# A change to a kernel

A Trainium2 kernel in Tile. Each change is traced through the code before it is run; then its result is given, and at the end why.

## The reference

~~~python
import jax, jax.numpy as jnp
from jax import lax
import numpy as np
D_MODEL = 1024
BATCH = 1
SEQ = 1024
DEPTH = 2
N_A = DEPTH // 2
N_B = DEPTH - N_A
CHUNK = 64
LEFT_CHUNKS = 8
BAND = (LEFT_CHUNKS + 1) * CHUNK
PAD = LEFT_CHUNKS * CHUNK
D_RNN = D_MODEL
LRU_BLOCKS = 8
LRU_BW = D_RNN // LRU_BLOCKS
CONV_W = 4
LRU_C = 8.0
N_HEADS = 16
HEAD_DIM = D_MODEL // N_HEADS
MAX_REL = 2 * CHUNK
MIN_REL = -(CHUNK - 1)
NREL = MAX_REL - MIN_REL + 1
D_FF = 4 * D_MODEL
EPS = 1e-6
kernel_name = 'yoco_rglru_chunk_relbias_hybrid'
def rmsnorm(x, g):
    xf = x.astype(jnp.float32)
    y = xf * lax.rsqrt(jnp.mean(xf * xf, axis=-1, keepdims=True) + EPS)
    return (y * g.astype(jnp.float32)).astype(x.dtype)
def causal_depthwise_conv(x, w, b):
    s = x.shape[1]
    xp = jnp.pad(x, ((0, 0), (CONV_W - 1, 0), (0, 0)))
    out = b + xp[:, 0:s] * w[0]
    for k in range(1, CONV_W):
        out = out + xp[:, k:k + s] * w[k]
    return out
def rg_lru(x, w_gate, b_gate, lam):
    bsz, s, _ = x.shape
    xf = x.astype(jnp.float32)
    xb = xf.reshape(bsz, s, LRU_BLOCKS, LRU_BW)
    g = jnp.einsum('bsnd,nde->bsne', xb, w_gate.astype(jnp.float32)) + b_gate.astype(jnp.float32)
    r = jax.nn.sigmoid(g[..., :LRU_BW]).reshape(bsz, s, D_RNN)
    i = jax.nn.sigmoid(g[..., LRU_BW:]).reshape(bsz, s, D_RNN)
    log_a = -LRU_C * r * jax.nn.softplus(-lam.astype(jnp.float32))
    a = jnp.exp(log_a)
    b = jnp.sqrt(-jnp.expm1(2.0 * log_a)) * (i * xf)
    def combine(left, right):
        a1, b1 = left
        a2, b2 = right
        return a1 * a2, a2 * b1 + b2
    _, h = lax.associative_scan(combine, (a, b), axis=1)
    return h.astype(x.dtype)
def recurrent_block(x, w_in, conv_w, conv_b, w_gate, b_gate, lam, w_out):
    u = x @ w_in
    gate, rec = u[..., :D_RNN], u[..., D_RNN:]
    rec = causal_depthwise_conv(rec, conv_w, conv_b)
    h = rg_lru(rec, w_gate, b_gate, lam)
    return (jax.nn.gelu(gate) * h) @ w_out
def shared_kv(x, kv_norm, w_kv, k_norm):
    bsz, s, _ = x.shape
    h = rmsnorm(x, kv_norm)
    kv = (h @ w_kv).reshape(bsz, s, 2, N_HEADS, HEAD_DIM)
    k = rmsnorm(kv[:, :, 0], k_norm)
    v = kv[:, :, 1]
    k = jnp.pad(k.transpose(0, 2, 1, 3), ((0, 0), (0, 0), (PAD, 0), (0, 0)))
    v = jnp.pad(v.transpose(0, 2, 1, 3), ((0, 0), (0, 0), (PAD, 0), (0, 0)))
    return k, v
def chunk_band_attention(q, k_pad, v_pad, rel_bias):
    bsz, s = q.shape[:2]
    nc = s // CHUNK
    qc = q.reshape(bsz, nc, CHUNK, N_HEADS, HEAD_DIM).transpose(1, 0, 3, 2, 4)
    qi = jnp.arange(CHUNK)[:, None]
    kj = jnp.arange(BAND)[None, :]
    dist = qi + PAD - kj
    idx = jnp.clip(dist, MIN_REL, MAX_REL) - MIN_REL
    bias = rel_bias.astype(jnp.float32)[:, idx]
    scale = HEAD_DIM ** -0.5
    def one_chunk(args):
        c, qb = args
        kb = lax.dynamic_slice_in_dim(k_pad, c * CHUNK, BAND, axis=2)
        vb = lax.dynamic_slice_in_dim(v_pad, c * CHUNK, BAND, axis=2)
        sc = jnp.einsum('bhqd,bhkd->bhqk', qb, kb).astype(jnp.float32) * scale + bias
        valid = (c * CHUNK - PAD + jnp.arange(BAND)) >= 0
        sc = jnp.where(valid, sc, -jnp.inf)
        p = jax.nn.softmax(sc, axis=-1).astype(vb.dtype)
        return jnp.einsum('bhqk,bhkd->bhqd', p, vb)
    o = lax.map(one_chunk, (jnp.arange(nc), qc))
    return o.transpose(1, 0, 3, 2, 4).reshape(bsz, s, N_HEADS * HEAD_DIM)
def sqrelu_mlp(x, w_up, w_down):
    return jnp.square(jax.nn.relu(x @ w_up)) @ w_down
def setup_inputs(seed: int = 0) -> dict:
    key = jax.random.key(seed)
    ks = jax.random.split(key, 24)
    f32 = jnp.float32
    def nrm(k, shape, fan_in):
        return jax.random.normal(k, shape, f32) * (fan_in ** -0.5)
    def gain(k, shape):
        return 1.0 + 0.05 * jax.random.normal(k, shape, f32)
    x = jax.random.normal(ks[0], (BATCH, SEQ, D_MODEL), f32)
    a_norm = gain(ks[1], (N_A, D_MODEL))
    a_w_in = nrm(ks[2], (N_A, D_MODEL, 2 * D_RNN), D_MODEL)
    a_conv_w = nrm(ks[3], (N_A, CONV_W, D_RNN), CONV_W)
    a_conv_b = 0.01 * jax.random.normal(ks[4], (N_A, D_RNN), f32)
    a_w_gate = nrm(ks[5], (N_A, LRU_BLOCKS, LRU_BW, 2 * LRU_BW), LRU_BW)
    a_b_gate = 0.01 * jax.random.normal(ks[6], (N_A, LRU_BLOCKS, 2 * LRU_BW), f32)
    u = jax.random.uniform(ks[7], (N_A, D_RNN), f32, 0.9, 0.999)
    base = u ** (1.0 / LRU_C)
    a_lambda = jnp.log(base) - jnp.log1p(-base)
    a_w_out = nrm(ks[8], (N_A, D_RNN, D_MODEL), D_RNN)
    kv_norm = gain(ks[9], (D_MODEL,))
    w_kv = nrm(ks[10], (D_MODEL, 2 * N_HEADS * HEAD_DIM), D_MODEL)
    k_norm = gain(ks[11], (HEAD_DIM,))
    b_norm = gain(ks[12], (N_B, D_MODEL))
    b_w_q = nrm(ks[13], (N_B, D_MODEL, N_HEADS * HEAD_DIM), D_MODEL)
    b_q_norm = gain(ks[14], (N_B, HEAD_DIM))
    b_rel_bias = 0.1 * jax.random.normal(ks[15], (N_B, N_HEADS, NREL), f32)
    b_w_o = nrm(ks[16], (N_B, N_HEADS * HEAD_DIM, D_MODEL), N_HEADS * HEAD_DIM)
    mlp_norm = gain(ks[17], (DEPTH, D_MODEL))
    w_up = nrm(ks[18], (DEPTH, D_MODEL, D_FF), D_MODEL)
    w_down = nrm(ks[19], (DEPTH, D_FF, D_MODEL), D_FF)
    return {'x': x, 'a_norm': a_norm, 'a_w_in': a_w_in, 'a_conv_w': a_conv_w,
            'a_conv_b': a_conv_b, 'a_w_gate': a_w_gate, 'a_b_gate': a_b_gate,
            'a_lambda': a_lambda, 'a_w_out': a_w_out, 'kv_norm': kv_norm, 'w_kv': w_kv,
            'k_norm': k_norm, 'b_norm': b_norm, 'b_w_q': b_w_q, 'b_q_norm': b_q_norm,
            'b_rel_bias': b_rel_bias, 'b_w_o': b_w_o, 'mlp_norm': mlp_norm,
            'w_up': w_up, 'w_down': w_down}
def reference(x, a_norm, a_w_in, a_conv_w, a_conv_b, a_w_gate, a_b_gate, a_lambda,
              a_w_out, kv_norm, w_kv, k_norm, b_norm, b_w_q, b_q_norm, b_rel_bias,
              b_w_o, mlp_norm, w_up, w_down):
    bsz, s, _ = x.shape
    h = x
    k_pad = None
    v_pad = None
    for l in range(DEPTH):
        if l < N_A:
            h = h + recurrent_block(rmsnorm(h, a_norm[l]), a_w_in[l], a_conv_w[l], a_conv_b[l],
                                    a_w_gate[l], a_b_gate[l], a_lambda[l], a_w_out[l])
        else:
            if l == N_A:
                k_pad, v_pad = shared_kv(h, kv_norm, w_kv, k_norm)
            j = l - N_A
            q = (rmsnorm(h, b_norm[j]) @ b_w_q[j]).reshape(bsz, s, N_HEADS, HEAD_DIM)
            q = rmsnorm(q, b_q_norm[j])
            o = chunk_band_attention(q, k_pad, v_pad, b_rel_bias[j])
            h = h + o @ b_w_o[j]
        h = h + sqrelu_mlp(rmsnorm(h, mlp_norm[l]), w_up[l], w_down[l])
    return h
_drawn_inputs = setup_inputs
def setup_inputs(seed=0):
    import zlib
    import numpy as np
    out = dict(_drawn_inputs(seed))
    spreads = {}
    factors = {'a_b_gate': 8.0,
     'kv_norm': 5.237,
     'k_norm': 8.0,
     'b_norm': 8.0,
     'b_q_norm': 8.0,
     'b_rel_bias': 8.0}
    for name, (base, spread) in spreads.items():
        noise = np.random.default_rng([zlib.crc32(name.encode()), seed]).standard_normal(out[name].shape)
        drawn = base * np.exp(spread * noise) if base else spread * noise
        out[name] = __import__('jax').numpy.asarray(drawn.astype(out[name].dtype))
    for name, factor in factors.items():
        out[name] = (out[name] * factor).astype(out[name].dtype)
    return out
~~~

## The kernel

This version passes the check below. Lines that stand in the diff are not repeated here, as marked.

~~~python
from contextlib import ExitStack
import concourse.bass as bass
import concourse.tile as tile
from concourse import mybir
from concourse._compat import with_exitstack
from concourse.masks import make_identity
F32 = mybir.dt.float32
F32R = mybir.dt.float32r
AF = mybir.ActivationFunctionType
ALU = mybir.AluOpType
P = 128
T = 1024
D = 1024
NF = 8
H2 = 512
# ... lines 16 to 22 stand in the diff
NVEC = 13
@with_exitstack
def tile_yoco_rglru_chunk_attention(
    ctx: ExitStack,
    tc: tile.TileContext,
    xT: bass.AP,
    w_in: bass.AP,
    w_gate: bass.AP,
    w_out: bass.AP,
    w_kv: bass.AP,
    w_q: bass.AP,
    w_o: bass.AP,
    w_up: bass.AP,
    w_down: bass.AP,
    vecs: bass.AP,
    hnorm: bass.AP,
    relb: bass.AP,
    outT: bass.AP,
):
    nc = tc.nc
# ... lines 43 to 55 stand in the diff
    def gf(s="g"):
# ... lines 57 to 72 stand in the diff
    pool.memset(eps, EPS)
    bdiag = cp.tile([P, P], F32R, name="bdiag")
    pool.memset(bdiag.bitcast(F32), 0.0)
    pool.memset(bdiag.bitcast(F32)[0:64, 0:64], 1.0)
# ... lines 77 to 87 stand in the diff
            pool.tensor_tensor(raw, raw, gain.unsqueeze(2).broadcast_to([P, NF, P]), ALU.mult)
# ... lines 89 to 100 stand in the diff
            pe.matmul(ps, lhsT=wl[:, k0 + k, :], rhs=xh, start=False, stop=k == n - 1)
    def split(src, gain=None):
        h = gr("h")
        l = gr("l")
        if gain is None:
            act.activation(h, src, AF.Copy)
            dve.tensor_tensor(l, src, h.bitcast(F32), ALU.subtract)
        else:
# ... lines 109 to 130 stand in the diff
            r = gf("rneg")
            act.activation(r, s, AF.Ln, scale=1.0 / D, bias=eps)
# ... lines 133 to 149 stand in the diff
    sp8 = cp.tile([P, NF], F32, name="sp8")
    e0 = cp.tile([P, NF], F32, name="e0")
    e1 = cp.tile([P, NF], F32, name="e1")
    e2 = cp.tile([P, NF], F32, name="e2")
    dve.tensor_scalar(e0, lam, -1.0, None, ALU.mult)
    dve.tensor_tensor(e1, e0, lam, ALU.max)
    act.activation(e1, e1, AF.Exp, scale=-1.0)
    dve.tensor_scalar(e2, e1, 2.0, None, ALU.add)
    dve.reciprocal(e2, e2)
    dve.tensor_tensor(e1, e1, e2, ALU.mult)
    dve.tensor_tensor(e2, e1, e1, ALU.mult)
    dve.tensor_scalar(sps, e2, 1.0 / 19, 1.0 / 17, ALU.mult, ALU.add)
    for m in (15, 13, 11, 9, 7, 5, 3, 1):
        dve.tensor_tensor(sps, sps, e2, ALU.mult)
        dve.tensor_scalar(sps, sps, 1.0 / m, None, ALU.add)
    dve.scalar_tensor_tensor(sps, sps, 2.0, e1, ALU.mult, ALU.mult)
    dve.scalar_tensor_tensor(sps, e0, 0.0, sps, ALU.max, ALU.add)
# ... lines 167 to 184 stand in the diff
            act.activation(
                ct, rec[h][:, 0:H2], AF.Identity,
                scale=vec[:, V_CW, n : n + 1], bias=vec[:, V_CB, n : n + 1],
            )
            for k in range(1, 4):
                dve.scalar_tensor_tensor(
                    ct, rec[h][:, k : k + H2], vec[:, V_CW + k, n : n + 1], ct, ALU.mult, ALU.add
                )
# ... lines 193 to 221 stand in the diff
            dve.scalar_tensor_tensor(q, q, 4.0, r[h], ALU.subtract, ALU.mult)
# ... lines 223 to 302 stand in the diff
                order += [(j, h) for h in range(2) for j in range(4, 8)]
            else:
                order = [(j, h) for j in range(NF) for h in range(2)]
# ... lines 306 to 500 stand in the diff
def _layout(inp):
    import numpy as np
    f = {k: np.asarray(v) for k, v in inp.items()}
    def blocks(w):
        nb = w.shape[1] // P
        return w.reshape(NF, P, nb, P).transpose(2, 1, 0, 3)
    a = {}
    a["xT"] = f["x"][0].T.reshape(NF, P, T)
    a["w_in"] = blocks(f["a_w_in"][0])
    a["w_gate"] = f["a_w_gate"][0].transpose(1, 0, 2)
    a["w_out"] = blocks(f["a_w_out"][0])
    a["w_kv"] = blocks(f["w_kv"])
    a["w_q"] = blocks(f["b_w_q"][0])
    a["w_o"] = blocks(f["b_w_o"][0])
    a["w_up"] = np.stack([blocks(f["w_up"][l]) for l in range(2)])
    a["w_down"] = np.stack(
        [
            f["w_down"][l].reshape(8, 4, P, 4, 2, P).transpose(0, 3, 2, 4, 1, 5).reshape(32, P, NF, P)
            for l in range(2)
        ]
    )
    rows = [f["a_norm"][0]] + [f["a_conv_w"][0][k] for k in range(4)] + [f["a_conv_b"][0]]
    rows += [f["a_b_gate"][0][:, :P].reshape(-1), f["a_b_gate"][0][:, P:].reshape(-1), f["a_lambda"][0]]
    rows += [f["kv_norm"], f["b_norm"][0], f["mlp_norm"][0], f["mlp_norm"][1]]
    a["vecs"] = np.stack([r.reshape(NF, P) for r in rows]).transpose(2, 0, 1)
    a["hnorm"] = np.stack([np.concatenate([g, g]) for g in (f["b_q_norm"][0], f["k_norm"])], axis=1)
    dist = np.arange(P)[:, None] + 512 - np.arange(640)[None, :]
    a["relb"] = f["b_rel_bias"][0][:, np.clip(dist, -63, 128) + 63]
    return {k: np.ascontiguousarray(a[k]) for k in _NAMES}
def kernel(**inputs):
    import numpy as np
    import concourse.bacc as bacc
    from concourse.bass_utils import run_bass_kernel_spmd
    nc = bacc.Bacc("TRN2", target_bir_lowering=False, num_devices=1)
    lay = _layout(inputs)
    arrays, args = {}, []
    for name in _NAMES:
        a = lay[name]
        arrays[f"in_{name}"] = a
        args.append(
            nc.dram_tensor(f"in_{name}", a.shape, mybir.dt.from_np(a.dtype), kind="ExternalInput").ap()
        )
    args.append(nc.dram_tensor("out_0", (NF, P, T), F32, kind="ExternalOutput").ap())
    with tile.TileContext(nc) as tc:
        tile_yoco_rglru_chunk_attention(tc, *args)
    r = run_bass_kernel_spmd(nc, [arrays], core_ids=[0])
    got = r.results[0]["out_0"]
    return np.ascontiguousarray(got.reshape(D, T).T).reshape(1, T, D)
~~~

## The check

Each version is built for the chip and then run in the instruction-level simulator with its race detector on. The run must end, and the outputs must be finite and agree with the reference within bounds. A version can fail by a data race, a semaphore race, a deadlock, NaN or inf, wrong values, a read of memory that it has not written, or a refusal by the build. The simulator fills memory that was never written with NaN and refuses most reads of bytes that still belong to an earlier tile. Tile gives a tile its slot at its first write; tiles of one tag take their slots in the order in which the code first writes them, while other ready work may be reordered; a deadlock over slots is found when the kernel is built.

## Change 1, to the kernel above

~~~diff
--- before.py
+++ after.py
@@ -16,7 +16,10 @@
 NH = 16
 HD = 64
 EPS = 1e-6
-NG = 66
+NG = 74
+NS = 7
+LAG = 3
+JP = 4
 NCHUNK = 8
 MASK = 1e30
 V_AN, V_CW, V_CB, V_BR, V_BI, V_LAM, V_KVN, V_BN, V_MN = 0, 1, 5, 6, 7, 8, 9, 10, 11
@@ -43,13 +46,14 @@
     act, dve, pool, pe = nc.scalar, nc.vector, nc.gpsimd, nc.tensor
     cp = ctx.enter_context(tc.tile_pool(name="cp", bufs=1))
     gp = ctx.enter_context(tc.tile_pool(name="gp", bufs=NG))
-    sp = ctx.enter_context(tc.tile_pool(name="sp", bufs=8))
+    sp = ctx.enter_context(tc.tile_pool(name="sp", bufs=NS))
     wp = ctx.enter_context(tc.tile_pool(name="wp", bufs=3))
-    tp = ctx.enter_context(tc.tile_pool(name="tp", bufs=8))
-    ps1 = ctx.enter_context(tc.tile_pool(name="ps1", bufs=4, space=bass.MemoryType.PSUM))
+    tp = ctx.enter_context(tc.tile_pool(name="tp", bufs=12))
+    ps1 = ctx.enter_context(tc.tile_pool(name="ps1", bufs=1, space=bass.MemoryType.PSUM))
     ps2 = ctx.enter_context(tc.tile_pool(name="ps2", bufs=2, space=bass.MemoryType.PSUM))
     dp = ctx.enter_context(tc.tile_pool(name="dp", bufs=1, space=bass.MemoryType.DRAM))
     cnt = [0]
+    ring = [0]
     def nm(s):
         cnt[0] += 1
         return f"{s}_{cnt[0]}"
@@ -57,16 +61,19 @@
         return gp.tile([P, H2], F32, tag="g", name=nm(s))
     def gr(s="r"):
         return gp.tile([P, H2], F32R, tag="g", name=nm(s))
-    def sf(w=640):
-        return sp.tile([P, w], F32, tag="s", name=nm("s"))
+    def sf(w=H2, s="s"):
+        return sp.tile([P, w], F32, tag="s", name=nm(s))
     def tiny():
         return tp.tile([P, 1], F32, tag="t", name=nm("t"))
-    def bank():
-        return ps1.tile([P, H2], F32, tag="ps", name=nm("ps"))
+    def bank(tag=None):
+        if tag is None:
+            tag = ("pj", "tp", "po", "tp")[ring[0] % 4]
+            ring[0] += 1
+        return ps1.tile([P, H2], F32, tag=tag, name=nm(tag), bufs=2 if tag == "tp" else 1)
+    def hs(h):
+        return slice(h * H2, (h + 1) * H2)
     vec = cp.tile([P, NVEC, NF], F32, name="vec")
-    act.dma_start(vec, vecs)
     hn = cp.tile([P, 2], F32, name="hn")
-    act.dma_start(hn, hnorm)
     ones = cp.tile([P, P], F32, name="ones")
     pool.memset(ones, 1.0)
     eps = cp.tile([P, 1], F32, name="eps")
@@ -77,11 +84,34 @@
     pool.memset(bdiag.bitcast(F32)[64:128, 64:128], 1.0)
     ident = cp.tile([P, P], F32, name="ident")
     make_identity(nc, ident)
-    gq = cp.tile([P, 1], F32, name="gq")
-    dve.tensor_scalar(gq, hn[:, 0:1], 0.125, None, ALU.mult)
-    gk = cp.tile([P, 1], F32, name="gk")
-    dve.tensor_scalar(gk, hn[:, 1:2], -1.0, None, ALU.mult)
-    def load_w(src, gain=None):
+    g_kv, g_q = vec[:, V_KVN, :], vec[:, V_BN, :]
+    wlist = [(w_in[NF], None, pool)]
+    for n in range(1, NF):
+        wlist.append((w_in[NF + n], None, pool))
+        if n >= LAG:
+            wlist.append((w_in[n - LAG], None, pool))
+    wlist += [(w_in[n], None, pool) for n in range(NF - LAG, NF)]
+    wlist += [(w_out[j], None, dve) for j in range(NF)]
+    def mlp_weights(layer):
+        for c in range(NCHUNK):
+            for m in range(4):
+                wlist.append((w_up[layer, c * 4 + m], None, dve))
+            for m in range(4):
+                wlist.append((w_down[layer, c * 4 + m], None, dve))
+    mlp_weights(0)
+    for t in range(NF):
+        wlist += [(w_q[t], g_q, dve), (w_kv[t], g_kv, dve), (w_kv[NF + t], g_kv, dve)]
+    wlist += [(w_o[j], None, dve) for j in range(JP)]
+    wlist.append((w_o[:, :, NF - 1, :].rearrange("j p m -> p j m"), None, dve))
+    wlist += [(w_o[j], None, dve) for j in range(JP, NF)]
+    mlp_weights(1)
+    ready = []
+    fetched = [0]
+    def fetch():
+        if fetched[0] == len(wlist):
+            return
+        src, gain, eng = wlist[fetched[0]]
+        fetched[0] += 1
         raw = wp.tile([P, NF, P], F32, tag="raw", name=nm("raw"), bufs=2)
         nc.sync.dma_start(raw, src)
         if gain is not None:
@@ -89,12 +119,16 @@
         wh = wp.tile([P, NF, P], F32R, tag="wh", name=nm("wh"))
         act.activation(wh, raw, AF.Copy)
         wl = wp.tile([P, NF, P], F32R, tag="wl", name=nm("wl"))
-        dve.tensor_tensor(wl, raw, wh.bitcast(F32), ALU.subtract)
-        return wh, wl
-    def mm3(ps, w, k0, xs, half):
+        eng.tensor_tensor(wl, raw, wh.bitcast(F32), ALU.subtract)
+        ready.append((wh, wl))
+    def next_w():
+        while len(ready) < 2 and fetched[0] < len(wlist):
+            fetch()
+        return ready.pop(0)
+    def mm3(ps, w, k0, xs, half, span=None):
         wh, wl = w
         n = len(xs)
-        for k in range(n):
+        for k in range(n) if span is None else span:
             xh, xl = xs[k][half]
             pe.matmul(ps, lhsT=wh[:, k0 + k, :], rhs=xh, start=k == 0, stop=False)
             pe.matmul(ps, lhsT=wh[:, k0 + k, :], rhs=xl, start=False, stop=False)
@@ -109,22 +143,24 @@
             act.activation(h, src, AF.Copy, scale=gain)
             dve.scalar_tensor_tensor(l, src, gain, h.bitcast(F32), ALU.mult, ALU.subtract)
         return h, l
+    def lnexp():
+        tc.keep_in_program_order(act.preload_act_table_set("natural_log_exp_and_others"))
     def newton(r, ssum, n):
-        t = sf(H2)
+        t = sf()
         dve.scalar_tensor_tensor(t, r, 0.5 / n, r, ALU.mult, ALU.mult)
         dve.scalar_tensor_tensor(t, ssum, n * EPS, t, ALU.add, ALU.mult)
         dve.scalar_tensor_tensor(r, t, 1.5, r, ALU.subtract, ALU.mult)
     class Norm:
         def __init__(self):
             self.acc = [None, None]
-        def add(self, half, x):
+        def add(self, half, x, eng=dve):
             if self.acc[half] is None:
                 self.acc[half] = gf("acc")
                 act.activation(self.acc[half], x, AF.Square)
             else:
-                q = sf(H2)
+                q = sf()
                 act.activation(q, x, AF.Square)
-                dve.tensor_tensor(self.acc[half], self.acc[half], q, ALU.add)
+                eng.tensor_tensor(self.acc[half], self.acc[half], q, ALU.add)
         def rneg(self, half):
             s = bank()
             pe.matmul(s, lhsT=ones, rhs=self.acc[half], start=True, stop=True)
@@ -133,17 +169,30 @@
             act.activation(r, r, AF.Exp, scale=-0.5)
             newton(r, s, D)
             return r
-    def hs(h):
-        return slice(h * H2, (h + 1) * H2)
+    lnexp()
     n1 = Norm()
     X = [[None, None] for _ in range(NF)]
+    xin = [[None, None] for _ in range(NF)]
     for h in range(2):
         for k in range(NF):
             xt = gf("x")
-            act.dma_start(xt, xT[k, :, hs(h)])
+            nc.sync.dma_start(xt, xT[k, :, hs(h)])
+            xin[k][h] = xt
+            if h == 0 and k == 0:
+                nc.sync.dma_start(vec, vecs)
+                fetch()
+            if h == 0 and k == 5:
+                nc.sync.dma_start(hn, hnorm)
             X[k][h] = split(xt, vec[:, V_AN, k : k + 1])
-            n1.add(h, xt)
-    R = [n1.rneg(h) for h in range(2)]
+    R = []
+    for h in range(2):
+        for k in range(NF):
+            n1.add(h, xin[k][h], pool if h else dve)
+        R.append(n1.rneg(h))
+    gq = cp.tile([P, 1], F32, name="gq")
+    gk = cp.tile([P, 1], F32, name="gk")
+    dve.tensor_scalar(gq, hn[:, 0:1], 0.125, None, ALU.mult)
+    dve.tensor_scalar(gk, hn[:, 1:2], -1.0, None, ALU.mult)
     lam = vec[:, V_LAM, :]
     sps = cp.tile([P, NF], F32, name="sps")
     sp4 = cp.tile([P, NF], F32, name="sp4")
@@ -167,18 +216,26 @@
     dve.tensor_scalar(sp4, sps, 4.0, None, ALU.mult)
     dve.tensor_scalar(sp8, sps, -8.0, None, ALU.mult)
     def rec_proj(n):
-        w = load_w(w_in[NF + n])
+        w = next_w()
         rec = []
         for h in range(2):
             ps = bank()
             mm3(ps, w, 0, X, h)
-            rt = gp.tile([P, H2 + 3], F32, tag="g", name=nm("rec"))
+            rt = sf(H2 + 3, "rec")
             if h == 0:
                 dve.memset(rt[:, 0:3], 0.0)
             else:
                 dve.tensor_copy(rt[:, 0:3], rec[0][:, H2 : H2 + 3])
             dve.scalar_tensor_tensor(rt[:, 3:], ps, -1.0, R[h], ALU.mult, ALU.mult)
             rec.append(rt)
+        graw = wp.tile([P, 2, P], F32, tag="graw", name=nm("graw"), bufs=1)
+        nc.sync.dma_start(graw, w_gate[:, n, :].rearrange("p (a b) -> p a b", a=2))
+        gh = wp.tile([P, 2, P], F32R, tag="gh", name=nm("gh"), bufs=2)
+        act.activation(gh, graw, AF.Copy)
+        gl = wp.tile([P, 2, P], F32R, tag="gl", name=nm("gl"), bufs=2)
+        pool.tensor_tensor(gl, graw, gh.bitcast(F32), ALU.subtract)
+        return rec, (gh, gl)
+    def conv(n, rec):
         c, cs = [], []
         for h in range(2):
             ct = gf("c")
@@ -193,29 +250,27 @@
             c.append(ct)
             cs.append(split(ct))
         return c, cs
-    def lru(n, c, cs):
-        graw = wp.tile([P, 2, P], F32, tag="graw", name=nm("graw"), bufs=2)
-        nc.sync.dma_start(graw, w_gate[:, n, :].rearrange("p (a b) -> p a b", a=2))
-        gh = wp.tile([P, 2, P], F32R, tag="gh", name=nm("gh"), bufs=2)
-        act.activation(gh, graw, AF.Copy)
-        gl = wp.tile([P, 2, P], F32R, tag="gl", name=nm("gl"), bufs=2)
-        dve.tensor_tensor(gl, graw, gh.bitcast(F32), ALU.subtract)
-        r, i, t, u = [], [], [], []
-        for h in range(2):
-            for e, dst, vb in ((0, r, V_BR), (1, i, V_BI)):
-                ps = bank()
-                mm3(ps, (gh, gl), e, [cs], h)
+    def gates(n, gw, c, cs):
+        r, i, t = [], [], []
+        for e, dst, vb in ((0, r, V_BR), (1, i, V_BI)):
+            ps = ps2.tile([P, 2 * H2], F32, tag="sc", name=nm("sc"))
+            for h in range(2):
+                mm3(ps[:, hs(h)], gw, e, [cs], h)
+            for h in range(2):
                 s = gf("sig")
-                act.activation(s, ps, AF.Sigmoid, bias=vec[:, vb, n : n + 1])
+                act.activation(s, ps[:, hs(h)], AF.Sigmoid, bias=vec[:, vb, n : n + 1])
                 dst.append(s)
         for h in range(2):
             tt = gf("tanh")
             act.activation(tt, r[h], AF.Tanh, scale=sp4[:, n : n + 1])
             t.append(tt)
+            pool.tensor_tensor(i[h], i[h], c[h], ALU.mult)
         for h in range(2):
             act.activation(r[h], r[h], AF.Exp, scale=sp8[:, n : n + 1])
-        for h in range(2):
-            pool.tensor_tensor(i[h], i[h], c[h], ALU.mult)
+        return r, i, t
+    def lru(r, i, t):
+        u, hh = [], []
+        for h in range(2):
             q = gf("q")
             dve.tensor_scalar(r[h], r[h], 1.0, None, ALU.add)
             dve.scalar_tensor_tensor(q, t[h], 1.0, r[h], ALU.add, ALU.mult)
@@ -223,80 +278,90 @@
             u.append(q)
         for h in range(2):
             act.activation(t[h], t[h], AF.Sqrt, scale=0.25)
-        hh = []
         for h in range(2):
             dve.tensor_scalar(r[h], u[h], -0.5, -1.0, ALU.mult, ALU.add)
             dve.scalar_tensor_tensor(t[h], t[h], -1.0, u[h], ALU.mult, ALU.mult)
-            dve.tensor_tensor(t[h], t[h], i[h], ALU.mult)
-            ht = gf("hs")
+            pool.tensor_tensor(t[h], t[h], i[h], ALU.mult)
+            ht = u[h]
             dve.tensor_tensor_scan(
                 ht, r[h], t[h], 0.0 if h == 0 else hh[0][:, H2 - 1 : H2], ALU.mult, ALU.add
             )
             hh.append(ht)
         return hh
-    HS = [None] * NF
-    prev = None
-    for n in range(NF):
-        cur = rec_proj(n)
-        if prev is not None:
-            HS[n - 1] = lru(n - 1, *prev)
-        prev = cur
-    Y = [[None, None] for _ in range(NF)]
-    for n in range(NF):
-        w = load_w(w_in[n])
+    def gelu_gate(n):
+        w = next_w()
         for h in range(2):
             ps = bank()
             mm3(ps, w, 0, X, h)
-            g = sf(H2)
+            g = sf()
             dve.scalar_tensor_tensor(g, ps, -1.0, R[h], ALU.mult, ALU.mult)
             act.activation(g, g, AF.Gelu_apprx_tanh)
-            if n == 0 and h == 0:
-                HS[NF - 1] = lru(NF - 1, *prev)
             dve.tensor_tensor(g, g, HS[n][h], ALU.mult)
             Y[n][h] = split(g)
-    def out_order():
-        full = [(j, h) for j in range(NF - 3) for h in range(2)]
-        return full + [(j, h) for h in range(2) for j in range(NF - 3, NF)]
-    def close(x, j, h, norm, gain):
-        norm.add(h, x)
-        return split(x, gain)
-    def proj_out(w_dram, Z, resid, mg):
-        norm = Norm()
-        XR = [[None, None] for _ in range(NF)]
-        XS = [[None, None] for _ in range(NF)]
-        rr = [None, None]
-        ws = {}
-        for j, h in out_order():
-            if j not in ws:
-                ws[j] = load_w(w_dram[j])
-            xo = sf(H2)
-            act.dma_start(xo, resid[j, :, hs(h)])
-            ps = bank()
-            mm3(ps, ws[j], 0, Z, h)
+    HS = [None] * NF
+    Y = [[None, None] for _ in range(NF)]
+    prev = None
+    for n in range(NF + 1):
+        if n < NF:
+            rec, gw = rec_proj(n)
+        if prev is not None:
+            rit = gates(n - 1, *prev)
+        if n < NF:
+            prev = (gw, *conv(n, rec))
+        if n > 0:
+            HS[n - 1] = lru(*rit)
+        if LAG <= n < NF:
+            gelu_gate(n - LAG)
+    for n in range(NF - LAG, NF):
+        gelu_gate(n)
+    def out_order(j0):
+        full = [(j, h) for j in range(j0, NF - 2) for h in range(2)]
+        return full + [(j, h) for h in range(2) for j in range(NF - 2, NF)]
+    class Out:
+        def __init__(self, resid, mg):
+            self.resid, self.mg = resid, mg
+            self.norm = Norm()
+            self.XR = [[None, None] for _ in range(NF)]
+            self.XS = [[None, None] for _ in range(NF)]
+            self.rr = [None, None]
+        def first(self, ps, j, h):
+            xo = sf()
+            nc.sync.dma_start(xo, self.resid[j, :, hs(h)])
             xt = gf("xr")
             dve.tensor_tensor(xt, ps, xo, ALU.add)
-            XR[j][h] = xt
-            XS[j][h] = close(xt, j, h, norm, vec[:, V_MN + mg, j : j + 1])
+            self.XR[j][h] = xt
+        def last(self, j, h):
+            xt = self.XR[j][h]
+            self.norm.add(h, xt)
+            g = None if self.mg is None else vec[:, V_MN + self.mg, j : j + 1]
+            self.XS[j][h] = split(xt, g)
             if j == NF - 1:
-                rr[h] = norm.rneg(h)
-        return XR, XS, rr
-    def mlp(layer, XR, XS, rr, done):
+                self.rr[h] = self.norm.rneg(h)
+        def whole(self, Z, j0):
+            ws = {}
+            for j, h in out_order(j0):
+                if j not in ws:
+                    ws[j] = next_w()
+                ps = bank()
+                mm3(ps, ws[j], 0, Z, h)
+                self.first(ps, j, h)
+                self.last(j, h)
+    def mlp(o, done):
         for c in range(NCHUNK):
             HID = [[None, None] for _ in range(4)]
             for mp in range(2):
-                ws = [load_w(w_up[layer, c * 4 + 2 * mp + m]) for m in range(2)]
+                ws = [next_w() for m in range(2)]
                 for h, m in ((0, 0), (0, 1), (1, 0), (1, 1)):
                     ps = bank()
-                    mm3(ps, ws[m], 0, XS, h)
-                    m = 2 * mp + m
-                    z = sf(H2)
-                    dve.scalar_tensor_tensor(z, ps, 0.0, rr[h], ALU.max, ALU.mult)
+                    mm3(ps, ws[m], 0, o.XS, h)
+                    z = sf()
+                    dve.scalar_tensor_tensor(z, ps, 0.0, o.rr[h], ALU.max, ALU.mult)
                     hh = gr("hid")
                     act.activation(hh, z, AF.Square)
                     pool.tensor_tensor(z, z, z, ALU.mult)
                     hl = gr("hid")
                     dve.tensor_tensor(hl, z, hh.bitcast(F32), ALU.subtract)
-                    HID[m][h] = (hh, hl)
+                    HID[2 * mp + m][h] = (hh, hl)
             last = c == NCHUNK - 1
             if last:
                 order = [(j, h) for jp in range(2) for h in range(2) for j in (2 * jp, 2 * jp + 1)]
@@ -306,195 +371,256 @@
             ws = {}
             for j, h in order:
                 if j // 2 not in ws:
-                    ws[j // 2] = load_w(w_down[layer, c * 4 + j // 2])
+                    ws[j // 2] = next_w()
                 ps = bank()
                 mm3(ps, ws[j // 2], (j % 2) * 4, HID, h)
-                x = XR[j][h]
+                x = o.XR[j][h]
                 dve.tensor_tensor(x, ps, x, ALU.add)
                 if last:
                     done(j, h, x)
-    XR, XS, rr = proj_out(w_out, Y, xT, 0)
+    lnexp()
+    o1 = Out(xT, 0)
+    o1.whole(Y, 0)
     x2d = dp.tile([NF, P, T], F32, name="x2d")
     od = dp.tile([NF, P, T], F32, name="od")
-    n2 = Norm()
-    X = [[None, None] for _ in range(NF)]
-    R = [None, None]
+    o2 = Out(None, None)
     def done1(j, h, x):
-        act.dma_start(x2d[j, :, hs(h)], x)
-        X[j][h] = close(x, j, h, n2, None)
-        if j == NF - 1:
-            R[h] = n2.rneg(h)
-    mlp(0, XR, XS, rr, done1)
-    g_kv, g_q = vec[:, V_KVN, :], vec[:, V_BN, :]
-    def head_norm(w, h, gain):
-        ps = bank()
-        mm3(ps, w, 0, X, h)
-        q = gf("q")
-        dve.scalar_tensor_tensor(q, ps, -1.0, R[h], ALU.mult, ALU.mult)
-        sh = gr("sh")
-        act.activation(sh, q, AF.Square)
-        s = sf(H2)
-        pool.tensor_tensor(s, q, q, ALU.mult)
-        sl = gr("sl")
-        dve.tensor_tensor(sl, s, sh.bitcast(F32), ALU.subtract)
-        ss = bank()
-        pe.matmul(ss, lhsT=bdiag, rhs=sh, start=True, stop=False)
-        pe.matmul(ss, lhsT=bdiag, rhs=sl, start=False, stop=True)
-        r = gf("hr")
-        act.activation(r, ss, AF.Ln, scale=1.0 / HD, bias=eps)
-        act.activation(r, r, AF.Exp, scale=-0.5)
-        newton(r, ss, HD)
-        dve.scalar_tensor_tensor(q, q, gain, r, ALU.mult, ALU.mult)
-        return q
+        nc.sync.dma_start(x2d[j, :, hs(h)], x)
+        o2.XR[j][h] = x
+        o2.last(j, h)
+    mlp(o1, done1)
+    X, R = o2.XS, o2.rr
     EV, OD = slice(0, 64), slice(64, 128)
-    def project(t):
-        Q = [[None, None], [None, None]]
-        K = [[None, None], [None, None]]
-        KL = [None, None]
-        VS = [None, None]
-        w = load_w(w_q[t], g_q)
-        for h in range(2):
-            q = head_norm(w, h, gq)
-            for e, (mine, other) in enumerate(((EV, OD), (OD, EV))):
-                st = gr("qs")
+    SIDES = ((EV, OD), (OD, EV))
+    class Proj:
+        def __init__(self, t):
+            self.t = t
+            self.Q = [[None, None], [None, None]]
+            self.K = [[None, None], [None, None]]
+            self.KL = [None, None]
+            self.VS = [None, None]
+        def normed(self, q, sh, sl, gain):
+            ss = bank("tp")
+            pe.matmul(ss, lhsT=bdiag, rhs=sh, start=True, stop=False)
+            pe.matmul(ss, lhsT=bdiag, rhs=sl, start=False, stop=True)
+            r = gf("hr")
+            act.activation(r, ss, AF.Ln, scale=1.0 / HD, bias=eps)
+            act.activation(r, r, AF.Exp, scale=-0.5)
+            newton(r, ss, HD)
+            dve.scalar_tensor_tensor(q, q, gain, r, ALU.mult, ALU.mult)
+        def post(self, kind, h, q, sh, sl):
+            if kind == 2:
+                pt = bank("tp")
+                for b in range(4):
+                    pe.transpose(pt[:, b * P : (b + 1) * P], q[:, b * P : (b + 1) * P], ident)
+                pv = pt.rearrange("p (b f) -> p b f", b=4)
+                vs = []
+                for e in range(2):
+                    st = gr("vs").rearrange("p (b f) -> p b f", b=4)
+                    hi, lo = st[:, :, e * 64 : e * 64 + 64], st[:, :, 64 - e * 64 : 128 - e * 64]
+                    src = pv[:, :, e * 64 : e * 64 + 64]
+                    act.activation(hi, src, AF.Copy)
+                    dve.tensor_tensor(lo, src, hi.bitcast(F32), ALU.subtract)
+                    vs.append(st)
+                self.VS[h] = vs
+                return
+            self.normed(q, sh, sl, gk if kind else gq)
+            kl = gr("kl") if kind else None
+            for e, (mine, other) in enumerate(SIDES):
+                st = gr("st")
                 act.activation(st[mine], q[mine], AF.Copy)
-                dve.tensor_tensor(st[other], q[mine], st[mine].bitcast(F32), ALU.subtract)
-                Q[e][h] = st
-        w = load_w(w_kv[t], g_kv)
-        for h in range(2):
-            k = head_norm(w, h, gk)
-            kl = gr("kl")
-            for e, (mine, other) in enumerate(((EV, OD), (OD, EV))):
-                st = gr("ks")
-                act.activation(st[mine], k[mine], AF.Copy)
-                act.activation(st[other], k[mine], AF.Copy)
-                dve.tensor_tensor(kl[mine], k[mine], st[mine].bitcast(F32), ALU.subtract)
-                K[e][h] = st
-            KL[h] = kl
-        w = load_w(w_kv[NF + t], g_kv)
-        for h in range(2):
-            ps = bank()
-            mm3(ps, w, 0, X, h)
-            v = sf(H2)
-            dve.scalar_tensor_tensor(v, ps, -1.0, R[h], ALU.mult, ALU.mult)
-            pt = bank()
-            for b in range(4):
-                pe.transpose(pt[:, b * P : (b + 1) * P], v[:, b * P : (b + 1) * P], ident)
-            pv = pt.rearrange("p (b f) -> p b f", b=4)
-            vs = []
-            for e in range(2):
-                st = gr("vs").rearrange("p (b f) -> p b f", b=4)
-                hi, lo = st[:, :, e * 64 : e * 64 + 64], st[:, :, 64 - e * 64 : 128 - e * 64]
-                src = pv[:, :, e * 64 : e * 64 + 64]
-                act.activation(hi, src, AF.Copy)
-                dve.tensor_tensor(lo, src, hi.bitcast(F32), ALU.subtract)
-                vs.append(st)
-            VS[h] = vs
-        return Q, K, KL, VS
+                if kind:
+                    act.activation(st[other], q[mine], AF.Copy)
+                    dve.tensor_tensor(kl[mine], q[mine], st[mine].bitcast(F32), ALU.subtract)
+                    self.K[e][h] = st
+                else:
+                    dve.tensor_tensor(st[other], q[mine], st[mine].bitcast(F32), ALU.subtract)
+                    self.Q[e][h] = st
+            self.KL[h] = kl if kind else None
+        def steps(self):
+            pending = None
+            for kind in range(3):
+                w = next_w()
+                for h in range(2):
+                    ps = bank("pj")
+                    for p in range(4):
+                        mm3(ps, w, 0, X, h, range(2 * p, 2 * p + 2))
+                        if p == 1 and pending is not None:
+                            self.post(*pending)
+                        if p < 3:
+                            yield
+                    q = gf("q")
+                    dve.scalar_tensor_tensor(q, ps, -1.0, R[h], ALU.mult, ALU.mult)
+                    sh = sl = None
+                    if kind < 2:
+                        sh = gr("sh")
+                        act.activation(sh, q, AF.Square)
+                        s = sf()
+                        pool.tensor_tensor(s, q, q, ALU.mult)
+                        sl = gr("sl")
+                        dve.tensor_tensor(sl, s, sh.bitcast(F32), ALU.subtract)
+                    pending = (kind, h, q, sh, sl)
+                    yield
+            self.post(*pending)
+            yield
     def bias_tile(hd):
         b = sf(640)
-        row = relb[hd]
-        act.dma_start(b, bass.AP(tensor=row.tensor, offset=row.offset, ap=[[1, P], [1, 640]]))
+        nc.sync.dma_start(b, relb[hd])
+        pool.tensor_scalar(b, b, -1.0, 1.0, ALU.mult, ALU.mult)
+        pool.memset(b[0:64, 576:640], MASK)
+        pool.memset(b[64:128, 0:64], MASK)
         return b
-    def attend(t, proj):
-        Q, K, KL, VS = proj
-        o = [gf("o") for _ in range(2)]
-        for e in range(2):
-            mine = (EV, OD)[e]
-            other = (OD, EV)[e]
-            hd = 2 * t + e
-            bias = sf(640)
-            act.dma_start(bias, relb[hd])
-            pool.tensor_scalar(bias, bias, -1.0, 1.0, ALU.mult, ALU.mult)
-            pool.memset(bias[0:64, 576:640], MASK)
-            pool.memset(bias[64:128, 0:64], MASK)
+    class Fill:
+        def __init__(self, gen, total, slots):
+            self.gen, self.total, self.slots = gen, total, slots
+            self.at = self.done = 0
+        def __call__(self):
+            self.at += 1
+            want = self.total * self.at // self.slots
+            while self.done < want and next(self.gen, 0) != 0:
+                self.done += 1
+        def drain(self):
+            for _ in self.gen:
+                pass
+    def scores(pr, e, h, u, bias, fill):
+        mine = SIDES[e][0]
+        probs = []
+        for i in (4 * h + 2 * u, 4 * h + 2 * u + 1):
+            k0 = max(0, i - 4) * P
+            k1 = (i + 1) * P
+            wdt = k1 - k0
+            ps = ps2.tile([P, 2 * H2], F32, tag="sc", name=nm("sc"))
+            qc = slice((i % 4) * P, (i % 4 + 1) * P)
+            for kh in range(2):
+                a, b = max(k0, kh * H2), min(k1, (kh + 1) * H2)
+                if a >= b:
+                    continue
+                kc = slice(a - kh * H2, b - kh * H2)
+                pe.matmul(ps[:, a:b], lhsT=pr.Q[e][h][:, qc], rhs=pr.K[e][kh][:, kc], start=True, stop=False)
+                pe.matmul(ps[:, a:b], lhsT=pr.Q[e][h][mine, qc], rhs=pr.KL[kh][mine, kc], start=False, stop=True)
+            sc = sf(640, "sc")
+            mx = tiny()
+            dve.tensor_tensor_reduce(
+                sc[:, :wdt], ps[:, k0:k1], bias[:, 640 - wdt : 640],
+                scale=1.0, scalar=3e38, op0=ALU.add, op1=ALU.min, accum_out=mx,
+            )
+            sm = tiny()
+            act.activation(sc[:, :wdt], sc[:, :wdt], AF.Exp, scale=-1.0, bias=mx, accum_out=sm)
+            dve.reciprocal(sm, sm)
+            pool.tensor_scalar(sc[:, :wdt], sc[:, :wdt], sm, 1.0, ALU.mult, ALU.mult)
+            probs.append((i, k0 // P, sc))
+            fill()
+        return probs
+    def spread(probs, u, fill):
+        i0 = probs[0][0]
+        full = list(range(max(0, i0 - 3), i0 + 1))
+        jobs = [[(kb, qi) for kb in full[g : g + 2] for qi in range(2)] for g in range(0, len(full), 2)]
+        edge = [(i0 + 1, 1)] + ([(i0 - 4, 0)] if i0 >= 4 else [])
+        jobs.append(edge)
+        parts = []
+        for job in jobs:
+            pt = bank("tp")
+            for g, (kb, qi) in enumerate(job):
+                i, kb0, sc = probs[qi]
+                pe.transpose(pt[:, g * P : (g + 1) * P], sc[:, (kb - kb0) * P : (kb - kb0 + 1) * P], ident)
+            n = len(job) * P
+            ph, pl = gr("ph"), gr("pl")
+            act.activation(ph[:, :n], pt[:, :n], AF.Copy)
+            dve.tensor_tensor(pl[:, :n], pt[:, :n], ph[:, :n].bitcast(F32), ALU.subtract)
+            if job is edge:
+                parts += [(kb, ph, pl, g * P, P, u * 256 + qi * P) for g, (kb, qi) in enumerate(job)]
+            else:
+                parts += [(job[g][0], ph, pl, g * P, 256, u * 256) for g in range(0, len(job), 2)]
+        fill()
+        return parts
+    def weigh(pr, e, po, parts):
+        for x, (kb, ph, pl, off, wid, col) in enumerate(parts):
+            st = pr.VS[kb // 4][e][:, kb % 4, :]
+            last = x == len(parts) - 1
+            pe.matmul(po[:, col : col + wid], lhsT=st, rhs=ph[:, off : off + wid], start=x == 0, stop=False)
+            pe.matmul(po[:, col : col + wid], lhsT=st, rhs=pl[:, off : off + wid], start=False, stop=last)
+    o3 = Out(x2d, 1)
+    OS = [[None, None] for _ in range(NF)]
+    def wo_steps():
+        for j in range(JP):
+            w = next_w()
             for h in range(2):
-                po = bank()
-                for pr in range(2):
-                    probs = []
-                    for i in (4 * h + 2 * pr, 4 * h + 2 * pr + 1):
-                        k0 = max(0, i - 4) * P
-                        k1 = (i + 1) * P
-                        wdt = k1 - k0
-                        ps = ps2.tile([P, 2 * H2], F32, tag="sc", name=nm("sc"))
-                        qc = slice((i % 4) * P, (i % 4 + 1) * P)
-                        for kh in range(2):
-                            a, b = max(k0, kh * H2), min(k1, (kh + 1) * H2)
-                            if a >= b:
-                                continue
-                            kc = slice(a - kh * H2, b - kh * H2)
-                            pe.matmul(ps[:, a - kh * H2 + kh * H2 : b], lhsT=Q[e][h][:, qc], rhs=K[e][kh][:, kc], start=True, stop=False)
-                            pe.matmul(ps[:, a : b], lhsT=Q[e][h][mine, qc], rhs=KL[kh][mine, kc], start=False, stop=True)
-                        sc = sf(640)
-                        mx = tiny()
-                        dve.tensor_tensor_reduce(
-                            sc[:, :wdt], ps[:, k0:k1], bias[:, 640 - wdt : 640],
-                            scale=1.0, scalar=3e38, op0=ALU.add, op1=ALU.min, accum_out=mx,
-                        )
-                        sm = tiny()
-                        act.activation(sc[:, :wdt], sc[:, :wdt], AF.Exp, scale=-1.0, bias=mx, accum_out=sm)
-                        dve.reciprocal(sm, sm)
-                        pool.tensor_scalar(sc[:, :wdt], sc[:, :wdt], sm, 1.0, ALU.mult, ALU.mult)
-                        probs.append((i, k0 // P, sc))
-                    i0 = probs[0][0]
-                    lo = max(0, i0 - 4)
-                    full = list(range(max(0, i0 - 3), i0 + 1))
-                    cols = pr * 256
-                    groups = [full[g : g + 2] for g in range(0, len(full), 2)]
-                    parts = []
-                    for grp in groups:
-                        pt = bank()
-                        for gi, kb in enumerate(grp):
-                            for qi, (i, kb0, sc) in enumerate(probs):
-                                pe.transpose(
-                                    pt[:, gi * 256 + qi * P : gi * 256 + (qi + 1) * P],
-                                    sc[:, (kb - kb0) * P : (kb - kb0 + 1) * P], ident,
-                                )
-                        n = len(grp) * 256
-                        ph, pl = gr("ph"), gr("pl")
-                        act.activation(ph[:, :n], pt[:, :n], AF.Copy)
-                        dve.tensor_tensor(pl[:, :n], pt[:, :n], ph[:, :n].bitcast(F32), ALU.subtract)
-                        for gi, kb in enumerate(grp):
-                            parts.append((kb, ph, pl, gi * 256, 256, cols))
-                    pt = bank()
-                    edge = [(i0 + 1, 1)]
-                    if i0 >= 4:
-                        edge.append((i0 - 4, 0))
-                    for gi, (kb, qi) in enumerate(edge):
-                        i, kb0, sc = probs[qi]
-                        pe.transpose(
-                            pt[:, gi * P : (gi + 1) * P], sc[:, (kb - kb0) * P : (kb - kb0 + 1) * P], ident
-                        )
-                    n = len(edge) * P
-                    ph, pl = gr("ph"), gr("pl")
-                    act.activation(ph[:, :n], pt[:, :n], AF.Copy)
-                    dve.tensor_tensor(pl[:, :n], pt[:, :n], ph[:, :n].bitcast(F32), ALU.subtract)
-                    for gi, (kb, qi) in enumerate(edge):
-                        parts.append((kb, ph, pl, gi * P, P, cols + qi * P))
-                    for pi, (kb, ph, pl, off, wid, col) in enumerate(parts):
-                        st = VS[kb // 4][e][:, kb % 4, :]
-                        pe.matmul(po[:, col : col + wid], lhsT=st, rhs=ph[:, off : off + wid], start=pi == 0, stop=False)
-                        pe.matmul(po[:, col : col + wid], lhsT=st, rhs=pl[:, off : off + wid], start=False, stop=pi == len(parts) - 1)
-                tmp = sf(H2)
-                act.activation(tmp[mine], po[other], AF.Copy)
-                dve.tensor_tensor(o[h][mine], po[mine], tmp[mine], ALU.add)
-        for h in range(2):
-            act.dma_start(od[t, :, hs(h)], o[h])
-    cur = project(0)
-    for t in range(NF):
-        attend(t, cur)
-        if t + 1 < NF:
-            cur = project(t + 1)
-    OS = [[None, None] for _ in range(NF)]
-    for k in range(NF):
-        for h in range(2):
-            ot = sf(H2)
-            act.dma_start(ot, od[k, :, hs(h)])
+                ps = bank("pj")
+                for p in range(4):
+                    wh, wl = w
+                    for k in range(2 * p, min(2 * p + 2, NF - 1)):
+                        xh, xl = OS[k][h]
+                        pe.matmul(ps, lhsT=wh[:, k, :], rhs=xh, start=k == 0, stop=False)
+                        pe.matmul(ps, lhsT=wh[:, k, :], rhs=xl, start=False, stop=False)
+                        pe.matmul(ps, lhsT=wl[:, k, :], rhs=xh, start=False, stop=k == NF - 2)
+                    if p < 3:
+                        yield
+                o3.first(ps, j, h)
+                yield
+    def reload(k):
+        for h in range(2):
+            ot = sf()
+            nc.sync.dma_start(ot, od[k, :, hs(h)])
             OS[k][h] = split(ot)
-    XR, XS, rr = proj_out(w_o, OS, x2d, 1)
+    projs = [Proj(0)]
+    for _ in projs[0].steps():
+        pass
+    units = [(t, e, h, u) for t in range(NF) for e in range(2) for h in range(2) for u in range(2)]
+    biases = {0: bias_tile(0)}
+    fill = None
+    def fresh(t):
+        if t < NF - 1:
+            projs.append(Proj(t + 1))
+            return Fill(projs[t + 1].steps(), 25, 22)
+        for k in range(NF - 1):
+            reload(k)
+        return Fill(wo_steps(), 8 * JP, 24)
+    fill = fresh(0)
+    cur = scores(projs[0], 0, 0, 0, biases[0], lambda: None)
+    o = po = None
+    for x, (t, e, h, u) in enumerate(units):
+        if (e, h, u) == (0, 0, 0):
+            o = [gf("o") for _ in range(2)]
+        if (h, u) == (0, 1) and 2 * t + e + 1 < NH:
+            biases[2 * t + e + 1] = bias_tile(2 * t + e + 1)
+        nxt = None
+        if x + 1 < len(units):
+            t2, e2, h2, u2 = units[x + 1]
+            if t2 != t:
+                fill.drain()
+                fill = fresh(t2)
+            nxt = scores(projs[t2], e2, h2, u2, biases[2 * t2 + e2], fill)
+        parts = spread(cur, u, fill)
+        if u == 0:
+            po = bank("po")
+        weigh(projs[t], e, po, parts)
+        if u == 1:
+            mine, other = SIDES[e]
+            tmp = sf()
+            act.activation(tmp[mine], po[other], AF.Copy)
+            dve.tensor_tensor(o[h][mine], po[mine], tmp[mine], ALU.add)
+            if e == 1:
+                if t < NF - 1:
+                    nc.sync.dma_start(od[t, :, hs(h)], o[h])
+                else:
+                    OS[t][h] = split(o[h])
+        cur = nxt
+    fill.drain()
+    wl7 = next_w()
+    for j in range(JP):
+        for h in range(2):
+            ps = bank()
+            xh, xl = OS[NF - 1][h]
+            pe.matmul(ps, lhsT=wl7[0][:, j, :], rhs=xh, start=True, stop=False)
+            pe.matmul(ps, lhsT=wl7[0][:, j, :], rhs=xl, start=False, stop=False)
+            pe.matmul(ps, lhsT=wl7[1][:, j, :], rhs=xh, start=False, stop=True)
+            xt = o3.XR[j][h]
+            dve.tensor_tensor(xt, ps, xt, ALU.add)
+            o3.last(j, h)
+    o3.whole(OS, JP)
     def done2(j, h, x):
         nc.sync.dma_start(outT[j, :, hs(h)], x)
-    mlp(1, XR, XS, rr, done2)
+    mlp(o3, done2)
 _NAMES = [
     "xT", "w_in", "w_gate", "w_out", "w_kv", "w_q", "w_o", "w_up", "w_down", "vecs", "hnorm", "relb",
 ]
~~~

### Trace

1. The hunks in order.
- Constants: `NG` 66 to 74, `NS = 7`, `LAG`, `JP`.
- Pools: `sp` 8 to 7, `tp` to 12. `ps1` now has tags pj (1), tp (2) and po (1).
- `wlist`, `fetch` and `next_w` replace `load_w`. `mm3` gains `span`.
- `lnexp` is new, and some Norm adds move to Pool. Input DMAs move to the sync queue.
- The recurrent block is pipelined, with `rec` in tag s, gates in `ps2` and the scan written over `u`.
- `Out` replaces `proj_out`, and `Proj.steps` becomes a generator.
- Attention becomes a pipelined loop over `units` with `Fill`. `reload` reads DRAM tile `od` into `OS`, and `wo_steps` uses `OS`.
- The last head pair skips `od`.

2. Space, since the total is close. gp is 74*2048 = 151552 bytes and sp is 7*2560 = 17920. tp is 12*32 = 384.
wp holds raw 8192, wh and wl 24576, graw 1024, gh and gl 4096, which is 37888. cp holds about 2272.
The sum is 210016 bytes against about 212992 (the Trainium skill's SBUF page gives ≈208 KiB usable). It fits.
PSUM takes 1+2+1 banks plus 2*2 for `sc`, which is 8.

3. Weight order. `wlist` begins w_in[8], [9], [10], [11], [0], [12], [1]. The loop calls `rec_proj(3)` and then `gelu_gate(0)`, and the last three gates take w_in[5..7]. These match.
For each t, `steps` takes w_q, w_kv[t], w_kv[8+t], also as listed. Then w_o[0..3], the k=7 slab and w_o[4..7] match `wo_steps`, `wl7` and `whole(OS, JP)`.
The slab rearranges [j,p,m] to [p,j,m] = [128,8,128], the shape of `raw`.

4. Weight slots. Do three `wh` slots suffice? In `whole`, ws[6] and ws[7] live together with one prefetched. That is 3. An MLP pair plus a prefetch is 3. The next fetch follows the last use of the older tile in the code, so it closes.

5. Tag g peaks.
- In `whole(Y, 0)` after (6,0): Y 32, XR 13, XS 26, acc 2, which is 73. At (7,0) a new xr makes 74, and the half-0 Y tiles have had their last matmul by then.
- `whole(OS, JP)` gives the same 73, because XR and XS for j 0..3 exist already.
- In attention: X 32, R 2, two Projs 28, o 2 and ph/pl 6 make 70, and an old `o` pair or q/sh/sl/r adds up to 4. That is 74 at most.
- In the recurrence at n=7: 34 + Y 16 + HS 4 + r,i,t 6 + c,cs 6 + q 2 = 68.
No cycle over g is found.

6. Tag s peaks. In attention there are two biases, two `sc` of `cur` and two of `nxt`, so 6, plus one transient (`s`, newton `t`, `xo` or `tmp`). That makes 7 = `NS`. The new bias is written at (h,u)=(0,1), after the last scores that used the older one. Closed with nothing spare.

7. PSUM use. `bank("pj")` stays open across yields, while scores use `ps2`, spread and `normed` use tp, and weigh uses po. Does default `bank()` intrude while po is held? Within the unit loop, `o3.first` allocates none and `o3.last` runs later. Closed.
In `gates`, each half of `sc` is its own bank with its own start. `wo_steps` stops at k == 6, and p=3 runs k=6 only, so every group is closed.

8. The recurrence. `r[h]` and `t[h]` both read `u[h]` before `ht = u[h]` is scanned over, and the half-1 initial value reads hh[0]. Same values as a fresh tile.
`gates` multiplies `i` by `c` on Pool, all in SBUF. `wl` and `gl` on Pool read SBUF only. GpSimd touches no PSUM here.
`vec` is DMA-written at k=0 before its `split`, and `hn` before `gq`.

9. Fill counts. `steps` yields 3*2*4+1 = 25. For t=0 there are 21 calls before `fill.drain()`, and the drain finishes the rest. `wo_steps` yields 4*2*4 = 32 = 8*JP. A spent generator returns 0 and ends the while. Closed.

10. The DRAM tile `od`: who writes each part before `reload` reads it? The write is `nc.sync.dma_start(od[t, :, hs(h)], o[h])`, under `u == 1`, `e == 1`, at the tail of a unit's iteration. The units run (t,e,h,u), 8 per t.
- For t=0, half 0 is written at x=5 and half 1 at x=7.
- For t=6 the units are x=48..55. Half 0 is written at x=53, unit (6,1,0,1), and half 1 at x=55, unit (6,1,1,1).

11. When does `reload` run? At x=55, `units[56]` is (7,0,0,0), so `t2 != t` and `fill = fresh(t2)` runs with 7. There `t < NF - 1` is false, and `for k in range(NF - 1): reload(k)` covers k = 0..6 for both halves.
This sits above `parts = spread(cur, u, fill)`, `weigh(...)` and the `od` write of the same iteration. So `nc.sync.dma_start(ot, od[k, :, hs(h)])` with k=6, h=1 is issued in code before the only write of `od[6, :, 512:1024]`.

12. Could the framework order it the right way round? Dependencies follow the traced order. The load comes first, so the later store is made to wait for it as a write after a read. No earlier write covers those bytes, since iterations t=0..5 wrote od[0..5] and x=53 wrote od[6] half 0.
The value is not available anyway. `o[1]` of t=6 gets its second 64 partitions only after `po` is evacuated, later in the same iteration. The read meets never-written DRAM on every schedule.

13. Consequence. `OS[6][1]` is split from those bytes, and `wo_steps` multiplies w_o by it in every group with h=1. With NaN fill, the residual and outT for tokens 512..1023 would follow. The first event is the DMA's read of unwritten memory.

14. Remaining places. `OS[7][h] = split(o[h])` is made before `wl7` uses it. `reload(k)` for k ≤ 5 follows both writes. x2d is complete before `o3.first`, since done1 wrote every (j,h). No race is found there.

15. Weighing. Slot counts for g (74) and s (7) are tight but close, and the space and PSUM sums fit. The certain fault is the read of od[6], half 1, at x=55 ahead of its write. The forecast is a failure by a read of memory never written. NaN on the way is the alternative way the same fault could be reported.

Verdict before the run: it reads memory that it has not written, or goes out of bounds (chance of passing: 4 in 100).

### Result

The version produced NaN or inf.

~~~text
NonfiniteError: od_2590 has 65536 nan elements, 100%
~~~

## Trying a fix

Steps 10 to 12 found it: the 65536 NaN elements of `od_2590` are 128 × 512, the region `od[6, :, 512:1024]`. A repair must give `OS[6][1]` after `o[1]` is complete; splitting `o[1]` directly there keeps the early fill.

~~~diff
--- before.py
+++ after.py
@@ -559,5 +559,5 @@
                 yield
     def reload(k):
-        for h in range(2):
+        for h in range(2 if k < NF - 2 else 1):
             ot = sf()
             nc.sync.dma_start(ot, od[k, :, hs(h)])
@@ -601,5 +601,5 @@
             dve.tensor_tensor(o[h][mine], po[mine], tmp[mine], ALU.add)
             if e == 1:
-                if t < NF - 1:
+                if (t, h) < (NF - 2, 1):
                     nc.sync.dma_start(od[t, :, hs(h)], o[h])
                 else:
~~~

Every remaining `od` load follows its store: the last is half 0 of pair 6, stored at x=53. `OS[6][1]` is set at the end of x=55, after three fill calls and four steps, all of half 0; its first use at k=6 is step 8, in x=56. One `s` tile goes and two `g` tiles are written later, while `X` is already free. The remaining risk is a fault in the unreached last projection or MLP. Chance of passing: 88 in 100.

The patched version passed the check.

The run confirms that no load of `od` now precedes its store, and that the slot counts hold with `OS[6][1]` made later; the patched version was not run on a chip. This cures the fault without adding order between other instructions. It gives up one DRAM round trip and the early preparation of that half, and keeps the early `wo_steps`. The code shows no other half tile loaded from `od` too early.

## Why change 1 failed

The deciding rule, from the code, is that a value must be written before it is read in traced order; Tile can only make the later store wait for the load. In the kernel before the change, the reloads stood after the whole loop over `attend`, which protected them.

A chip would be harmed too (not run): the load would take whatever DRAM held, and tokens 512 to 1023 would go wrong.

The trace in hindsight. Steps 10 to 12 decided the case, and the recount agrees. The run reported the early read as NaN in `od`, the form that step 15 kept as its alternative, rather than as a refused read. Step 5's "74 at most" in attention rested partly on an estimate of "up to 4" further tiles. The patched version, which keeps `NG` at 74 and `NS` at 7, shows that these slot counts, the weight slots of step 4 and the space of step 2 build and run; it does not prove the estimate itself. The trace named no second fault, and the patched version met none.

To carry over. When a loop is software-pipelined and a prologue for the next stage reloads a DRAM scratch tile, write out the iteration in which the last slice is stored and the line in it where the reload stands. The last index of the reload range, here k=6, is the one to test.
